# A change to a kernel

A Trainium2 kernel in raw Bass. Each change is traced through the code before it is run; then its result is given, and at the end why.

## The inputs

From the reference program:

~~~python
D_MODEL = 1024
BATCH = 1
SEQ = 1024
DEPTH = 2
GRID_W = 64
CTX_LEN = 256
N_EVEN = (DEPTH + 1) // 2
N_ODD = DEPTH // 2
N_MOD = 6
EPS = 1e-6
POOL_WINDOWS = (2, 4, 8, 16)
N_POOL = 4
POOL_GROUP = 3 * D_MODEL // 16
POOL_WIDTH = N_POOL * POOL_GROUP
FOURIER_WIDTH = D_MODEL // 4
AB_WIDTH = POOL_WIDTH + FOURIER_WIDTH
HEAD_DIM = 64
N_Q_HEADS = D_MODEL // 128
N_KV_HEADS = N_Q_HEADS // 4
GQA_GROUP = N_Q_HEADS // N_KV_HEADS
WINDOW = 128
BLOCK = 128
ROPE_THETA = 10000.0
RWKV_HEADS = D_MODEL // 128
RWKV_WIDTH = RWKV_HEADS * HEAD_DIM
DECAY_LORA = 64
AAA_LORA = 64
GATE_LORA = 128
GN_EPS = 64e-5
ATT_WIDTH = N_Q_HEADS * HEAD_DIM
KV_WIDTH = N_KV_HEADS * HEAD_DIM
CD_SIZES = (ATT_WIDTH, KV_WIDTH, KV_WIDTH, 3 * RWKV_WIDTH, DECAY_LORA, AAA_LORA, GATE_LORA)
CD_WIDTH = 2560
CD_OUT = ATT_WIDTH + RWKV_WIDTH
D_FF = 2816
kernel_name = 'hybrid_pool_fourier_swa_rwkv7_dit'
~~~

The reference program's inputs, by name, type and shape:

~~~text
x: float32 [1, 1024, 1024]
c: float32 [1, 1024]
ctx: float32 [1, 256, 1024]
c_ctx: float32 [1024]
ada_w: float32 [2, 1024, 6144]
ada_b: float32 [2, 6144]
norm1: float32 [2, 1024]
norm2: float32 [2, 1024]
ffn_up: float32 [2, 1024, 5632]
ffn_conv: float32 [2, 3, 5632]
ffn_down: float32 [2, 2816, 1024]
ab_w_in: float32 [1, 1024, 1024]
pool_w: float32 [1, 4, 192, 192]
pool_scale: float32 [1, 768]
fourier_w: float32 [1, 256, 256]
ab_w_out: float32 [1, 1024, 1024]
cd_w_in: float32 [1, 1024, 2560]
q_norm: float32 [1, 64]
k_norm: float32 [1, 64]
attn_sink: float32 [1, 8]
rwkv_conv: float32 [1, 3, 1536]
rwkv_w0: float32 [1, 2, 512]
rwkv_w2: float32 [1, 2, 64, 512]
rwkv_a0: float32 [1, 2, 512]
rwkv_a2: float32 [1, 2, 64, 512]
rwkv_k_k: float32 [1, 512]
rwkv_k_a: float32 [1, 512]
rwkv_r_k: float32 [1, 8, 64]
rwkv_lnx_w: float32 [1, 512]
rwkv_lnx_b: float32 [1, 512]
rwkv_g_up: float32 [1, 128, 512]
cd_w_out: float32 [1, 1024, 1024]
~~~

## The kernel

This version passes the check below. Parts that the changes do not touch are left out, as marked.

~~~python
import numpy as np
import concourse.bass as bass
from concourse import mybir
ALU = mybir.AluOpType
ACT = mybir.ActivationFunctionType
AX = mybir.AxisListType
F32 = mybir.dt.float32
F32R = mybir.dt.float32r
P = 128
D = 1024
KT = D // P
SEQ = 1024
CTX = 256
# ... lines 14 to 26 left out
class Chain:
    def __init__(self, eng, sem, base=0):
        self.eng, self.sem, self.n, self.base = eng, sem, 0, base
    def link(self, ins):
        ins.then_inc(self.sem, 1)
        self.n += 1
        self.eng.wait_ge(self.sem, self.n + self.base)
class Kernel:
    def __init__(self, nc, a, out):
# ... lines 36 to 38 left out
        self.sems = []
# ... lines 40 to 65 left out
        self.ps = nc.psum_tensor("ps", [P, 2, 4, 512], F32).__enter__()
    def place(self, name, shape, dt, at=None):
# ... lines 68 to 72 left out
    def sem(self, name):
        sem = self.nc.alloc_semaphore(name)
        self.sems.append(sem)
        return sem
    def phase_over(self):
        self.nc.clear_and_free_semaphores(self.sems)
        self.nc.all_engine_barrier(sem_only=True)
        self.sems = []
# ... lines 81 to 92 left out
class Weights:
# ... lines 94 to 107 left out
    def divide_one(self, pool, raw, slot, nth, turn, to=None):
        K = self.K
        hi, lo = to or (K.whi[:, slot, :], K.wlo[:, slot, :])
        pool.wait_ge(self.loaded[raw], 16 * (turn + 1))
# ... lines 112 to 116 left out
    mm = None
    w = slice(sub * P, (sub + 1) * P)
    for n, (wt, x) in enumerate([(K.whi, xhi), (K.whi, xlo), (K.wlo, xhi)]):
        for c, (at, width) in enumerate(cols):
# ... lines 121 to 132 left out
        mm = pe.matmul(bank[32 * j:32 * j + 32, :], K.cond[:, k, :], piece[:, i * 512:(i + 1) * 512],
                       start=k == 0, stop=k == KT - 1)
# ... lines 135 to 137 left out
        mm = pe.transpose(bank[:, b * P:(b + 1) * P], row[:, b * P:(b + 1) * P], K.eye[:, :])
# ... lines 139 to 146 left out
def gains_of(dve, K, n, conds=(0, 1)):
    part = 1 if n % 2 == 0 else 4
    g = K.S("norm").rearrange("p (n k) -> p n k", n=4)
    for c in conds:
        ins = dve.scalar_tensor_tensor(K.gs[:, n, :, c], K.mod[:, n // 2, part * KT:(part + 1) * KT, c],
                                       1.0, g[:, n, :], ALU.add, ALU.mult)
    return ins
class NormStream:
    CHUNKS = [(0, 512, 0), (512, 512, 0), (1024, 256, 1)]
# ... lines 156 to 168 left out
    def bank(self, c):
        return self.K.ps[:, c % 2, 3, :]
# ... lines 171 to 176 left out
        return sum(1 for i in range(8 * c + k) if i % 8 in self.POOL_KS)
    def by_dve(self, c, k):
        return 8 * c + k - self.pooled(c, k)
    def act_square(self, act, m):
# ... lines 181 to 183 left out
        to = self.acc[:, :] if m == 0 else self.sq[:, m % 2, :]
        act.activation(to, K.h[:, m, :], ACT.Square).then_inc(self.squared, 1)
# ... lines 186 to 190 left out
    def pe_sums(self, pe, c):
        at, w, _ = self.CHUNKS[c]
        pe.wait_ge(self.acc_done, KT - 1)
        if c >= 2:
            pe.wait_ge(self.scaled, 8 * (c - 1))
# ... lines 196 to 200 left out
        at, w, _ = self.CHUNKS[c]
# ... lines 202 to 205 left out
        at, w, _ = self.CHUNKS[c]
# ... lines 207 to 210 left out
        at, w, _ = self.CHUNKS[c]
# ... lines 212 to 217 left out
    def dve_scale(self, dve, c, k):
        at, w, _ = self.CHUNKS[c]
# ... lines 220 to 227 left out
        dve.scalar_tensor_tensor(self.t[:, i % self.RING, 0:w], self.K.h[:, k, at:at + w], self.gain(c, k),
                                 self.bank(c)[:, 0:w], ALU.mult, ALU.mult).then_inc(self.scaled, 1)
    def act_hi(self, act, c, k):
        at, w, _ = self.CHUNKS[c]
        i = 8 * c + k
        act.wait_ge(self.scaled, i + 1)
# ... lines 234 to 244 left out
        at, w, _ = self.CHUNKS[c]
# ... lines 246 to 250 left out
        at, w, _ = self.CHUNKS[c]
# ... lines 252 to 263 left out
        mm = pe.matmul(K.ps[:, slot, c, 0:width], wt[:, s, w], x[:, k, at:at + width],
                       start=start and n == 0, stop=stop and n == 2)
    return mm
class TokenNorm(NormStream):
# ... lines 268 to 280 left out
    def act_square(self, act, c, m):
        at, w, _ = self.CHUNKS[c]
# ... lines 283 to 289 left out
        to = self.accs[c % 2][:, 0:w] if m == 0 else self.sq[:, m % 2, 0:w]
        act.activation(to, self.K.h[:, m, at:at + w], ACT.Square).then_inc(self.squared, 1)
# ... lines 292 to 298 left out
    def pe_sums(self, pe, c):
        w = self.CHUNKS[c][1]
        pe.wait_ge(self.acc_done, (KT - 1) * (c + 1))
        if c >= 2:
            pe.wait_ge(self.scaled, KT * (c - 1))
# ... lines 304 to 319 left out
def start_phase(K):
# ... lines 321 to 351 left out
    with nc.Block() as block:
# ... lines 353 to 402 left out
        def _(act):
# ... lines 404 to 414 left out
            act.copy(row[:, :], K.ps[:, 0, 0, :]).then_inc(row_out, 1)
# ... lines 416 to 421 left out
            def evict(m):
                act.wait_ge(done, m + 1)
                z = bank_cols(K, m % 2)
                if m < 6:
                    act.copy(K.za[:, m, ZA_AT[0]:ZA_AT[0] + SEQ], z[:, 0:SEQ])
                    act.copy(K.za[:, m, ZA_AT[1]:ZA_AT[1] + CTX], z[:, SEQ:NT]).then_inc(stored, 1)
                else:
                    act.copy(K.zb[:, m - 6, :], z).then_inc(stored, 1)
            act.wait_ge(zeroed, 3)
            for m in range(KT):
                if m == 2:
                    for half in range(2):
                        act.wait_ge(g_done, half + 1)
                        act.copy(K.dft_g[:, half, :], K.ps[:, 1, 3, :]).then_inc(g_out, 1)
                evict(m)
                if m == 3:
                    act.wait_ge(piece_used, 16)
                    act.copy(row2[:, :], K.ps[:, 0, 3, :]).then_inc(row_out, 1)
                if m == 6:
                    act.wait_ge(piece_used, 32)
                    act.copy(row2[:, :], K.ps[:, 0, 3, :]).then_inc(row_out, 1)
# ... lines 443 to 561 left out
def add_gated(dve, K, layer, part, m, slot, segs):
    for c, (at, n) in enumerate(segs):
        ins = dve.scalar_tensor_tensor(K.h[:, m, at:at + n], bank_cols(K, slot)[:, at:at + n],
                                       K.part(layer, part, m, c), K.h[:, m, at:at + n], ALU.mult, ALU.add)
    return ins
class OutProduct:
# ... lines 568 to 573 left out
        self.chunks = self.norm.CHUNKS[0:n_chunks]
# ... lines 575 to 588 left out
        at = SEQ + (k % 2) * P
# ... lines 590 to 617 left out
    def round_y(self, act, c, k):
        at, w, _ = self.chunks[c]
# ... lines 620 to 622 left out
        act.copy(self.K.uhi[:, k, x], self.y[k][:, x]).then_inc(self.y_hi, 1)
    def split_y(self, dve, c, k):
        K = self.K
        at, w, _ = self.chunks[c]
# ... lines 627 to 631 left out
        at, w, _ = self.chunks[c]
# ... lines 633 to 656 left out
        for c, (at, w, cond) in enumerate(self.chunks):
# ... lines 658 to 694 left out
    for at, n in segs:
# ... lines 696 to 702 left out
class InProduct:
# ... lines 704 to 741 left out
        for c, (at, w) in enumerate(COLS[:2]):
# ... lines 743 to 764 left out
    def act(self, act):
# ... lines 766 to 778 left out
        for m in range(ZT + 1):
# ... lines 780 to 792 left out
            elif m == 18:
                act.activation(st[0:64, m % 3, :], z[0:64, :], ACT.Tanh)
                act.copy(st[64:128, m % 3, :], z[64:128, :]).then_inc(self.ready, 1)
            elif m == 19:
                act.activation(o, z, ACT.Sigmoid).then_inc(self.ready, 1)
            else:
                act.copy(o, z).then_inc(self.ready, 1)
# ... lines 800 to 841 left out
        at = 96 + (4 * e + r if r < 4 else 32 + 8 * e + 2 * (r - 4))
# ... lines 843 to 861 left out
def ffn_phase(K, tag, dram, layer, cols, segs, y_dram=None, out=None):
# ... lines 863 to 878 left out
    chunks = norm.CHUNKS[0:len(cols)]
# ... lines 880 to 883 left out
        at = tap0 + t * 44 + (q % 2) * FT + q // 2 + 2 * g
# ... lines 885 to 905 left out
    with nc.Block() as block:
        @block.sync
        def _(sp):
            proj.load(sp)
            W.load(sp)
            if out is not None:
# ... lines 912 to 915 left out
                sp.wait_ge(stored, 16 * KT * len(chunks))
# ... lines 917 to 920 left out
        def _(pool):
            all_ks = [(c, k) for c in range(len(cols)) for k in norm.POOL_KS]
            def up(g, par):
# ... lines 924 to 929 left out
                for q in range(4):
# ... lines 931 to 938 left out
                    turn = (2 * g if is_early(g) else 3 * g - 1) + q // 2
# ... lines 940 to 1068 left out
        def _(dve):
# ... lines 1070 to 1092 left out
            def down(g, par):
                for m in range(KT):
                    dve.wait_ge(down_done, 8 * g + m + 1)
                    if m == 1:
                        h = K.h[:, m, 0:SEQ].rearrange("p (b c) -> p b c", b=2)
                        ins = dve.scalar_tensor_tensor(h, K.ps[:, :, 3, :], K.part(layer, 5, m, 0), h, ALU.mult, ALU.add)
                        if ctx:
                            h = K.h[:, m, SEQ:NT]
                            ins = dve.scalar_tensor_tensor(h, K.ps[:, 1, 2, 0:CTX], K.part(layer, 5, m, 1), h, ALU.mult,
                                                           ALU.add)
                        ins.then_inc(added, 1)
# ... lines 1104 to 1124 left out
def pool_fourier_phase(K):
    nc, a = K.nc, K.a
    za, zb = K.za, K.zb
    HALF = SEQ // 2
# ... lines 1129 to 1145 left out
    yb_done, dve_own, ya_done, y_out, y_hi, y_split = [
        K.sem(f"mix_{x}") for x in ("yb", "dve_own", "ya", "y_out", "y_hi", "y_split")]
    outs = [(0, [0, 1]), (1, [0, 1, 2]), (2, [1, 2])]
    order = [6, 7] + list(range(6))
    with nc.Block() as block:
# ... lines 1151 to 1171 left out
        def _(pe):
# ... lines 1173 to 1216 left out
            for half in range(2):
                for o, ins in outs:
                    m = 3 * half + o
                    pe.wait_ge(y_out, max(2, m + 1))
# ... lines 1221 to 1228 left out
        def _(act):
            for t in range(NPQ):
                act.wait_ge(pq_done, t + 1)
                n = 256 if t == FT4 else 512
                act.copy(PQ[:, t, 0:n], K.ps[:, 1, t % 3, 0:n]).then_inc(pq_out, 1)
            for n, m in enumerate(order):
# ... lines 1235 to 1240 left out
                if m >= 6:
                    act.copy(even[:, m - 6, :], K.ps[:, 0, 2 * (m - 6), :])
                    act.copy(yt[:, HALF:HALF + 1], K.ps[:, 1, m - 6, CTX:CTX + 1])
                    act.copy(yt[:, SEQ:NT], K.ps[:, 1, m - 6, 0:CTX]).then_inc(y_out, 1)
                else:
                    act.activation(yt[:, :], bank_cols(K, m % 2), ACT.Identity,
                                   scale=K.S("pool_scale")[:, m:m + 1]).then_inc(y_out, 1)
        @block.vector
        def _(dve):
            for s, op in enumerate((ALU.add, ALU.subtract)):
                dve.tensor_tensor(fold[:, s, :, 1:HALF], zb[:, :, 1:HALF], zb[:, :, SEQ - 1:HALF:-1], op).then_inc(folded, 1)
# ... lines 1252 to 1254 left out
            for n, m in enumerate(order):
                dve.wait_ge(y_out, n + 1)
# ... lines 1257 to 1264 left out
def attention_phase(K):
# ... lines 1266 to 1269 left out
    at = [K.u_at]
# ... lines 1271 to 1275 left out
    X = buf("x", [P, NT + 2 * SEQ])
# ... lines 1277 to 1311 left out
    S = lambda n: K.sem("att_" + n)
# ... lines 1313 to 1317 left out
        S(x) for x in ("factor", "normed", "turned", "cos", "sin", "roped")]
# ... lines 1319 to 1321 left out
        S(x) for x in ("scored", "maxed", "topped", "exp", "ds", "es", "den", "rden")]
    p_turned, p_act, p_dve, pv_done, rs_done, y_done = [
        S(x) for x in ("p_turned", "p_act", "p_dve", "pv", "rs", "y")]
    stored = [S("stored0"), S("stored1")]
    CHUNKS = [(2, 0, 512), (2, SEQ, CTX), (0, 0, 512), (1, 0, 512), (2, 512, 512), (0, 512, 512), (1, 512, 512)]
# ... lines 1327 to 1330 left out
    bank = lambda n: K.ps[:, n // 4, n % 4, :]
# ... lines 1332 to 1341 left out
    def tiles(b):
        return keys(b) + [8, 9]
# ... lines 1344 to 1376 left out
    with nc.Block() as block:
# ... lines 1378 to 1406 left out
        def _(pool):
# ... lines 1408 to 1419 left out
            def low_of(c, blocks):
# ... lines 1421 to 1425 left out
                for hh in range(1 if c in (3, Q10B) else 2):
                    pool.wait_ge(q_hi, 2 * q_seq(c) + hh + 1)
                    src, dst = slice(64 * hh, 64 * hh + 64), slice(64 - 64 * hh, 128 - 64 * hh)
# ... lines 1429 to 1461 left out
        def _(pe):
# ... lines 1463 to 1477 left out
            def turn(c):
# ... lines 1479 to 1628 left out
        def _(act):
# ... lines 1630 to 1643 left out
            def high(c):
# ... lines 1645 to 1650 left out
                if x == 2:
                    act.copy(khi[:, g, col:col + w], X[:, r]).then_inc(k_hi, 1)
# ... lines 1653 to 1655 left out
                for hh in range(2):
                    q = slice(64 * hh, 64 * hh + 64)
                    act.copy(qs[q, 2 * x + hh, col:col + w], X[q, r]).then_inc(q_hi, 1)
# ... lines 1659 to 1675 left out
            def p_copy(b, j):
# ... lines 1677 to 1682 left out
                act.copy(pT[:, t % RING, :, :].rearrange("p h c -> p (h c)"), pt_ps(t)).then_inc(p_act, 1)
            def spread_out(b):
# ... lines 1685 to 1687 left out
                act.copy(rs[:, :], rs_ps).then_inc(rs_done, 1)
# ... lines 1689 to 1734 left out
        def _(dve):
# ... lines 1736 to 1752 left out
            def low_of(c):
# ... lines 1754 to 1760 left out
                for hh in ((1,) if c in (3, Q10B) else (0, 1)):
                    dve.wait_ge(q_hi, 2 * q_seq(c) + hh + 1)
                    src, dst = slice(64 * hh, 64 * hh + 64), slice(64 - 64 * hh, 128 - 64 * hh)
# ... lines 1764 to 1774 left out
            def maximum(b, h):
                g, i, s, n = b // NB, b % NB, b % 2, 4 * b + h
                dve.wait_ge(scored, n + 1)
                dve.reduce_max(mx[:, s, h:h + 1], s_ps(n)[:, 0:P * len(tiles(b))], AX.X).then_inc(maxed, 1)
# ... lines 1779 to 1849 left out
CL = 64
# ... lines 1851 to 1855 left out
TILES = PAIRS * TOK
RGROUPS = TILES // 2
LV = 5
NS = 3
GAP = 5
STAGES = 5 + 2 * LV
GN_EPS = 64e-5
class Rwkv:
    def __init__(self, K):
        self.K = K
        self.at, self.low = K.u_at, K.w_at
        keep, low = self.keep, self.low_keep
        self.AZ = K.place("rw_az", [P, NS, 4, P], F32, at=K.ring_at)
        self.PX = K.place("rw_px", [P, NS, 4, CL], F32, at=K.ring_at + 6144)
        self.M = K.place("rw_m", [P, NS, 4, CL], F32, at=K.ring_at + 12288)
        self.TS = low("ts", [P, NS, 22, CL])
        self.XT = low("xt", [P, NS, 4, CL])
        self.X = low("x", [P, NS, 2, P])
        self.TW = low("tw", [P, NS, 4, P])
        self.XT0 = keep("xt0", [P, NS, 4, CL])
        self.ar = keep("ar", [P, 3, 2, 2, 2, P])
# ... lines 1877 to 1880 left out
        self.HP = keep("HP", [P, 2, NC, CL])
# ... lines 1882 to 1886 left out
        self.S = keep("S", [P, 2, 2, CL])
# ... lines 1888 to 1895 left out
        self.cx = keep("cx", [P, 2, 256])
        self.e1 = keep("e1", [P, 2, 256])
        self.kk = keep("kk", [P, 256])
# ... lines 1899 to 1904 left out
        self.mask = keep("mask", [P, 3, 2, CL])
        self.level = keep("level", [P, 7, CL])
# ... lines 1907 to 1922 left out
        t = self.K.place("rw_" + name, shape, F32, at=self.low)
        self.low += -(-4 * int(np.prod(shape[1:])) // 32) * 32
        assert self.low <= self.K.u_at, name
        return t
def rwkv_phase(K):
    nc, a = K.nc, K.a
    R = Rwkv(K)
    TS, AZ, M, PX, TW, XT0, XT, X = R.TS, R.AZ, R.M, R.PX, R.TW, R.XT0, R.XT, R.X
    def sems(name, n=NS):
# ... lines 1932 to 1939 stand in the diff
    (const_in, tail_in, eyes, one_set, halves, b1_ready, b1_read, b2_ready, b2_read, s_init, sg_done, kk2_done,
     c_done, cx_done, e_done, pend_done, x_done, km_done, inv_done, akk_done, scaled, sum_done, bp_done,
     be_done, squared, inv_v_done, shifted, moved, move_out, read, read_out, fin, y_early_in) = [K.sem("rw_" + n) for n in (
         "const_in", "tail_in", "eyes", "one_set", "halves", "b1_ready", "b1_read", "b2_ready", "b2_read",
         "s_init", "sg_done", "kk2_done", "c_done", "cx_done", "e_done", "pend_done", "x_done", "km_done",
         "inv_done", "akk_done", "scaled", "sum_done", "bp_done", "be_done", "squared", "inv_v_done", "shifted",
         "moved", "move_out", "read", "read_out", "fin", "y_early_in")]
    both = [(c, hp) for hp in range(2) for c in range(2)]
    HALF = [slice(0, 64), slice(64, 128)]
# ... lines 1949 to 1958 left out
    def latents_upto(g):
        return sum(latent_group(x) for x in range(g + 1))
# ... lines 1961 to 1963 left out
    FIRST, DRAIN, LAST = -2 * GAP, 5 * TILES + 10, 5 * TILES + 33
    def tile_at(k, age):
        i = k // GAP - age
        return (i, k % GAP + GAP * age) if 0 <= i < TILES else None
    def follow(k):
        i, e = (k - 16) // GAP, (k - 16) % GAP
        return (i // TOK, 2 * (i % TOK) + e // 2) if k >= 16 and i < TILES and e in (0, 2) else None
    def trail(k):
# ... lines 1972 to 1974 left out
        i, e = (k - 1) // GAP - TOK, (k - 1) % GAP
# ... lines 1976 to 2004 left out
        return ([(0, NC - 2 + n)] if n < 2 else []) + ([(1, 4 + n)] if 4 + n < NC else [])
    LAST_STEPS = [x for k in range(DRAIN, LAST) for x in last_steps(k)]
    LAST_MOVES = [x for x in LAST_STEPS if x[1] < NC - 1]
    def uses_b1(k):
        return bool(b1_job(k) or [x for x in scans(k) if x[2] < NC - 1 or latent(ORDER[direction(x[0], x[1])][x[2] // 2])])
    def turn_at(k):
        for age in range(NS):
            x = tile_at(k, age)
            if x is not None and 3 <= x[1] < 3 + 2 * LV and x[1] % 2:
# ... lines 2014 to 2021 stand in the diff
    def direction(which, p):
        return p % 2 if which == 0 else 1 - p % 2
# ... lines 2024 to 2042 stand in the diff
    def spread_read(g):
        return b1_after(slot_of(g, SPREAD))
    def sums_read(g):
        return b2_after(slot_of(g, SUMS))
    def bonus_read(g):
        return b1_after(slot_of(g, BONUS))
    def gate_read(g):
        while not latent_group(g):
            g -= 1
# ... lines 2052 to 2062 left out
    BETA, KAPPA, VALUE, BR, KA, KR = 0, 4, 8, 10, 14, 18
    def at(kind, h, d):
        return kind + 2 * d + h
# ... lines 2066 to 2073 left out
    def bank(s, b):
        return K.ps[:, s // 2, 2 * (s % 2) + b, :]
    def banks(s):
        return K.ps[:, s // 2, 2 * (s % 2):2 * (s % 2) + 2, :]
    B1, B2 = K.ps[:, 1, 2, :], K.ps[:, 1, 3, :]
    def units(ap):
        return ap.rearrange("p (h d) c -> p h d c", h=2)
    def over_heads(m):
        return m.rearrange("p (o d) c -> p o d c", o=1).to_broadcast([P, 2, 2, CL])
    def both_ways(x):
        return x.rearrange("p (o c) -> p o c", o=1).to_broadcast([P, 2, 256])
    def y_turns(s, turn):
        return sum(latent(token_tile(i)) for i in range(s, s + NS * turn, NS))
    SIDE = [slice(0, 64), slice(64, 128)]
    with nc.Block() as engines:
        @engines.sync
        def _(sp):
# ... lines 2091 to 2111 left out
            for g in range(RGROUPS):
                if g + 2 < RGROUPS:
                    sp.wait_ge(be_done, g + 1)
                    sp.wait_ge(bp_done, latents_upto(g))
                    if g:
                        sp.wait_ge(b2_read, gate_read(g))
                    load(g + 2)
                if g + 3 < RGROUPS:
                    i = 2 * g + 1
                    sp.wait_ge(turned[i % NS], i // NS + 1)
# ... lines 2122 to 2132 left out
            while done < 4 * PAIRS:
                p, j = done // 4, done % 4 + 1
                if done == 4 * PAIRS - 4:
                    i = TILES - 1
                    sp.wait_ge(o_out[i % NS], i // NS + 1)
                    sp.wait_ge(o_done[(i - 1) % NS], (i - 1) // NS + 1)
# ... lines 2139 to 2148 left out
        def _(pool):
# ... lines 2150 to 2157 left out
            pool.memset(R.one[:, 0, 0::CL], 0.0).then_inc(one_set, 1)
            pool.memset(R.one[:, 1, CL - 1::CL], 0.0).then_inc(one_set, 1)
# ... lines 2160 to 2163 left out
            for k in range(FIRST, LAST):
                g, r = prep(k)
                if g is not None and r == SUMS:
                    pool.wait_ge(b2_read, sums_read(g))
                    pool.tensor_tensor(R.inv[:, :], R.ss[:, :], R.expo[:, :], ALU.pow).then_inc(inv_done, 1)
                t = tail_at(k, 1)
                if t is not None:
                    n = tails_before(*t)
                    pool.wait_ge(b2_read, var_read(n))
                    pool.tensor_tensor(R.inv_v[:, :], R.sv[:, :], R.expo[:, :], ALU.pow).then_inc(inv_v_done, 1)
        @engines.tensor
        def _(pe):
# ... lines 2176 to 2186 left out
            def background(k):
                g, r = prep(k)
                if uses_b1(k):
                    pe.wait_ge(b1_read, B1_USED[k])
                    if lora_before(k) is not None:
                        pe.wait_ge(b2_read, b2_after(lora_before(k)))
                    for which, p, n in scans(k):
# ... lines 2194 to 2198 left out
                        pe.wait_ge(o_out[i % NS], i // NS + 1)
# ... lines 2200 to 2224 left out
            def last_scans(k):
                if k == DRAIN:
                    pe.wait_ge(b1_read, B1_USED[DRAIN])
                    for i in range(TILES - NS, TILES):
                        pe.wait_ge(o_out[i % NS], i // NS + 1)
                        pe.wait_ge(y_out[i % NS], y_turns(i % NS, i // NS + 1))
# ... lines 2231 to 2247 left out
            def rows(k):
                g, r = prep(k)
                if uses_b2(k):
                    pe.wait_ge(b2_read, b2_rows(k))
                    if g is not None and r in LORA:
# ... lines 2253 to 2256 left out
                        for part, side in ((0, 0), (1, 1), (0, 1), (1, 0)):
                            to = (B2[:, 0:256], B1[:, 256:512])[part]
                            mm = pe.matmul(to[SIDE[side], :], R.mats[SIDE[part], g // 5, way, 64 * side:64 * side + 64],
                                           R.wal[SIDE[part], g % 2, :], start=True, stop=True)
                    if g is not None and r == SUMS:
                        pe.wait_ge(kk2_done, g + 1)
                        pe.wait_ge(one_set, 8)
                        for tl in range(2):
                            mm = pe.matmul(B2[:, 2 * tl:2 * tl + 2], R.kk2[:, tl * P:(tl + 1) * P], R.heads[:, :],
                                           start=True, stop=True)
                    t = tail_at(k, 1)
                    if t is not None:
                        pe.wait_ge(squared, tails_before(*t) + 1)
                        for tl in range(2):
                            mm = pe.matmul(B2[:, 8 + 2 * tl:10 + 2 * tl], R.sq[:, tl * P:(tl + 1) * P], R.heads[:, :],
                                           start=True, stop=True)
                    if g is not None and r == GATE and latent_group(g):
                        n = sum(1 for x in range(g % 2, g + 1, 2) if latent_group(x))
                        pe.wait_ge(gl_in[g % 2], 16 * n)
                        mm = pe.matmul(B2[:, 0:256], R.mats[:, g // 5, 2, :], R.gl[:, g % 2, :], start=True, stop=True)
                    mm.then_inc(b2_ready, 1)
            def tile_step(k, age):
                i, n = tile_at(k, age)
                s, turn, t = i % NS, i // NS, token_tile(i)
                g, tl = i // 2, t % 2
                b0, b1 = bank(s, 0), bank(s, 1)
                ar = R.ar[:, g % 3, tl]
                def toks(c):
                    return slice(tl * P + 64 * c, tl * P + 64 * c + 64)
                if n == 0:
                    if turn:
                        pe.wait_ge(o_out[s], turn)
                        pe.wait_ge(y_out[s], y_turns(s, turn))
# ... lines 2290 to 2292 left out
                    flat = banks(s).rearrange("p b c -> p (b c)")
                    for d in range(2):
                        pe.transpose(flat[:, d * P:(d + 1) * P], ar[:, d, 0, :], K.eye[:, :])
                        for kind, src in enumerate((R.beta, R.kappa)):
                            pe.transpose(flat[:, 256 * (1 + kind) + d * P:256 * (1 + kind) + (d + 1) * P],
                                         src[:, g % 3, d, tl * P:(tl + 1) * P], K.eye[:, :])
                    mm = pe.transpose(flat[:, 768:896], R.v[:, g % 3, tl * P:(tl + 1) * P], K.eye[:, :])
                    mm.then_inc(turned[s], 1)
                elif n == 1:
# ... lines 2302 to 2318 stand in the diff
                    j = (n - 3) // 2
                    if j == 0:
                        pe.wait_ge(m_out[s], turn + 1)
                    else:
                        pe.wait_ge(xt_out[s], LV * turn + j)
                    xt = XT if j else XT0
                    for h in range(2):
                        for c in range(2):
                            for d in range(2):
# ... lines 2328 to 2334 stand in the diff
                    mm.then_inc(b2_ready, 1)
                elif n < 3 + 2 * LV:
                    j = (n - 4) // 2
                    pe.wait_ge(b2_read, x_read(i, j))
                    pe.wait_ge(p_out[s], LV * turn + j + 1)
# ... lines 2340 to 2363 stand in the diff
                    for d in range(2):
                        for c, hp in both:
# ... lines 2366 to 2379 stand in the diff
                            for c, hp in both:
# ... lines 2381 to 2387 stand in the diff
                for what in PE_ORDER[k % 10]:
                    if what in AGES:
                        if tile_at(k, AGES.index(what)) is not None:
                            tile_step(k, AGES.index(what))
                    elif what == "b":
                        background(k)
                    else:
                        rows(k)
            for k in range(DRAIN, LAST):
# ... lines 2397 to 2400 left out
        def _(act):
# ... lines 2402 to 2413 left out
            def lora(k):
                g, r = prep(k)
                if g is not None and r in LORA:
# ... lines 2417 to 2422 left out
                    act.wait_ge(b2_ready, b2_after(k))
                    act.activation(R.sg[:, way, :], B2[:, 0:256], ACT.Tanh, bias=R.der[:, p, way:way + 1], scale=0.5)
                    act.activation(R.ta[:, way, :], B1[:, 256:512], ACT.Tanh, bias=R.der[:, p, 2 + way:3 + way],
                                   scale=0.5).then_inc(b2_read, 1)
                    act.wait_ge(b2_read, b2_after(k))
                    act.activation(R.sg[:, way, :], R.sg[:, way, :], ACT.Copy, bias=0.5, scale=0.5).then_inc(sg_done, 1)
            def sums(k):
                g, r = prep(k)
                t = tail_at(k, 1)
                if g is not None and r == SUMS or t is not None:
                    act.wait_ge(b2_ready, b2_after(k))
                    if t is not None:
# ... lines 2435 to 2438 left out
                        ins = act.activation(R.sv[:, :], B2[:, 8:12], ACT.Identity, bias=R.geps[:, 0:1], scale=1.0 / 64)
                    if g is not None and r == SUMS:
                        ins = act.activation(R.ss[:, :], B2[:, 0:4], ACT.Identity, bias=K.epsc[:, 0:1])
                    ins.then_inc(b2_read, 1)
            def keys(k):
                g, r = prep(k)
                if g is not None and r == LORA[1]:
                    p = g // 5
                    if g:
                        act.wait_ge(scaled, 3 * g)
# ... lines 2449 to 2451 left out
            def decays(k):
                g, r = prep(k)
                if g is not None and r == 4:
                    p = g // 5
                    at = group_cols(g) // CL
                    act.wait_ge(cx_done, g + 1)
                    act.activation(R.cx[:, :, :], R.cx[:, :, :], ACT.Exp, scale=-DECAY).then_inc(e_done, 1)
                    act.activation(R.e1[:, :, :], R.c[:, :, :], ACT.Exp, scale=-DECAY).then_inc(e_done, 1)
                    act.activation(R.pend[:, p % 2, 0, at:at + 4], R.c[:, 0, CL - 1::CL], ACT.Exp, scale=-DECAY)
                    act.activation(R.pend[:, p % 2, 1, at:at + 4], R.c[:, 1, 0::CL], ACT.Exp,
# ... lines 2462 to 2464 left out
            def gates(k):
                g, r = prep(k)
                if g is not None and r == GATE and latent_group(g):
                    at = group_cols(g)
                    act.wait_ge(b2_ready, b2_after(k))
# ... lines 2470 to 2472 left out
                    act.copy(R.gate[:, p % 2, at:at + 256], B2[:, 0:256]).then_inc(b2_read, 1)
# ... lines 2474 to 2478 left out
                    act.activation(R.sq[:, :], R.yc[:, n % 2, :], ACT.Square).then_inc(squared, 1)
            def tile_step(k, age):
                i, n = tile_at(k, age)
                s, turn, t = i % NS, i // NS, token_tile(i)
                b0, b1 = bank(s, 0), bank(s, 1)
                if n == 0:
                    act.wait_ge(turned[s], turn + 1)
                    act.copy(AZ[:, s, :, 0:64].rearrange("p (h d) c -> p d h c", d=2),
                             b0[:, 0:256].rearrange("p (d h c) -> p d h c", d=2, h=2))
# ... lines 2488 to 2494 stand in the diff
                    act.wait_ge(sq_done[s], LV * turn + j + 1)
# ... lines 2496 to 2503 stand in the diff
                elif n == 4 + 2 * LV and latent(t):
                    act.wait_ge(o_out[s], turn + 1)
                    p = i // TOK
                    if p:
                        j = i % TOK // 2
                        if j:
                            act.wait_ge(b1_read, centre_read(tails_before(p - 1, j)))
                    act.copy(R.Y[:, t * P:(t + 1) * P].rearrange("p (c x) -> p c x", c=2),
                             banks(s)[:, :, 384:448]).then_inc(y_out[s], 1)
            for k in range(FIRST, DRAIN):
                for what in ACT_ORDER[k % 10]:
                    if what in AGES:
                        if tile_at(k, AGES.index(what)) is not None:
# ... lines 2517 to 2535 left out
        def _(dve):
            eye = K.eye2[:, :].rearrange("p (o c) -> p o c", o=1).to_broadcast([P, NS * 4, CL])
            for x in (M, XT0):
                ins = dve.tensor_copy(x[:, :, :, :].rearrange("p s u c -> p (s u) c"), eye)
            ins.then_inc(eyes, 1)
            def background(k):
                g, r = prep(k)
                for which, x in ((0, follow(k)), (1, trail(k))):
                    if x is not None and x[1] == 0:
                        d = direction(which, x[0])
                        i = TOK * x[0] + ORDER[x[0] % 2].index(ORDER[d][0])
                        dve.wait_ge(o_out[i % NS], i // NS + 1)
# ... lines 2548 to 2553 left out
                for which, p, n in scans(k):
# ... lines 2555 to 2557 left out
                    if n < NC - 1:
                        dve.wait_ge(o_out[i % NS], i // NS + 1)
                        ins = dve.scalar_tensor_tensor(R.S[:, which, (n + 1) % 2, :], B1[:, which * 64:which * 64 + 64],
                                                 R.pend[:, p % 2, d, c:c + 1], R.HP[:, d, c, :], ALU.mult, ALU.add)
                for which, p, n in scans(k):
# ... lines 2563 to 2565 left out
                    if latent(t):
                        dve.wait_ge(y_out[i % NS], y_turns(i % NS, i // NS + 1))
                        y = R.Y[:, c * CL:(c + 1) * CL]
                        ins = dve.tensor_tensor(y, y, B1[:, 128 + which * 64:192 + which * 64], ALU.add)
                b = B1[:, 256:512]
                if g is not None and r == SPREAD:
                    ins = dve.scalar_tensor_tensor(R.kk[:, :], R.k_in[:, g % 2, :], R.vec[:, g // 5, 4:5], b, ALU.mult,
                                                   ALU.mult)
                if g is not None and r == BONUS and latent_group(g):
                    at = group_cols(g)
                    dve.wait_ge(v_in[g % 3], 16 * (g // 3 + 1))
                    ins = dve.tensor_tensor(R.bonus[:, g // 5 % 2, at:at + 256], b, R.v[:, g % 3, :], ALU.mult)
                t = tail_at(k, 0)
                if t is not None:
# ... lines 2580 to 2585 left out
                    ins = dve.scalar_tensor_tensor(R.yc[:, n % 2, :], b, -1.0 / 64, R.Y[:, at:at + 256], ALU.mult, ALU.add)
                t = tail_at(k, 2)
                if t is not None:
# ... lines 2589 to 2591 left out
                    ins = dve.scalar_tensor_tensor(R.z[:, n % 2, :], R.yc[:, n % 2, :], R.vec[:, p, 7:8], b, ALU.mult, ALU.mult)
                ins.then_inc(b1_read, 1)
            def last_scans(k):
                for which, n in last_steps(k):
# ... lines 2596 to 2606 left out
                    y = R.Y[:, c * CL:(c + 1) * CL]
                    dve.tensor_tensor(y, y, bank(1, n % 2)[:, 0:64] if which else bank(2, 1)[:, 0:64],
                                      ALU.add).then_inc(read_out, 1)
            def finish(k):
# ... lines 2611 to 2620 left out
                dve.wait_ge(b2_read, gate_read(5 * p + t[1]))
                dve.tensor_tensor(z, z, R.gate[:, p % 2, at:at + 256], ALU.mult).then_inc(fin, 1)
            def prepare(k):
# ... lines 2624 to 2636 left out
                if r == 3:
                    dve.wait_ge(c_done, 2 * g + 2)
                    dve.tensor_tensor(R.cx[:, :, :], R.c[:, :, :], R.sg[:, :, :], ALU.subtract).then_inc(cx_done, 1)
                    dve.wait_ge(x_done, g + 1)
                    dve.tensor_tensor(R.km[:, :, :], R.km[:, :, :], both_ways(R.k_in[:, b, :]), ALU.mult).then_inc(km_done, 1)
                if r == 4:
                    dve.wait_ge(b1_read, spread_read(g))
                    dve.wait_ge(x_done, g + 1)
                    dve.scalar_tensor_tensor(R.ta[:, :, :], R.ta[:, :, :], 1.0, both_ways(R.kk[:, :]), ALU.add,
                                             ALU.mult).then_inc(akk_done, 1)
                tiles = lambda x: x.rearrange("p d (t c) -> p t d c", t=2)
                if r == 5:
                    dve.wait_ge(e_done, 3 * g + 1)
                    if g >= 3:
# ... lines 2651 to 2658 stand in the diff
                if r == 6:
                    dve.wait_ge(r_in[b], 16 * (g // 2 + 1))
                    dve.tensor_tensor(R.ar[:, g % 3, :, :, 1, :], tiles(R.e1[:, :, :]), tiles(both_ways(R.r_in[:, b, :])),
                                      ALU.mult).then_inc(scaled, 1)
                    if latent_group(g):
                        n = latents_upto(g)
                        dve.tensor_tensor(R.bp[:, :], R.km[:, 0, :], R.km[:, 1, :], ALU.add).then_inc(sum_done, 1)
                        dve.wait_ge(sum_done, n)
                        dve.scalar_tensor_tensor(R.bp[:, :], R.r_in[:, b, :], R.vec[:, p, 6:7], R.bp[:, :], ALU.mult,
# ... lines 2668 to 2672 left out
            def tile_step(k, age):
                i, n = tile_at(k, age)
                s, turn, t = i % NS, i // NS, token_tile(i)
                b0, b1 = bank(s, 0), bank(s, 1)
                if n == 1:
                    dve.wait_ge(pairs[s], turn + 1)
                    dve.wait_ge(tail_in, 32)
                    dve.tensor_tensor(TS[:, s, BR:BR + 12, :].rearrange("p (q h) c -> p h q c", h=2),
                                      banks(s)[:, :, 128:512].rearrange("p h (q c) -> p h q c", c=CL),
                                      R.mask[:, :, :, :].rearrange("p (o k) d c -> p o (k d) c", o=1)
                                      .to_broadcast([P, 2, 6, CL]), ALU.mult).then_inc(masked[s], 1)
                    dve.copy_predicated(units(XT0[:, s]), over_heads(R.level[:, 0:2, :]).bitcast(mybir.dt.uint32),
                                        banks(s)[:, :, 0:128].rearrange("p h (d c) -> p h d c", d=2)
                                        ).then_inc(xt0_out[s], 1)
                elif n == 2:
                    dve.wait_ge(crossed[s], turn + 1)
                    dve.copy_predicated(units(M[:, s]), over_heads(R.mask[:, 1, ::-1, :]).bitcast(mybir.dt.uint32),
                                        banks(s)[:, :, 0:P].rearrange("p h (d c) -> p h d c", d=2)).then_inc(m_out[s], 1)
                elif 3 <= n < 3 + 2 * LV and n % 2 == 1:
                    j = (n - 3) // 2
                    dve.wait_ge(p_done[s], LV * turn + j + 1)
                    dve.tensor_tensor(PX[:, s].rearrange("p (b h) c -> p b h c", b=2),
                                      banks(s)[:, :, 0:128].rearrange("p b (h c) -> p b h c", h=2),
                                      R.level[:, 2 + j, :].rearrange("p (o q c) -> p o q c", o=1, q=1)
                                      .to_broadcast([P, 2, 2, CL]), ALU.mult).then_inc(p_out[s], 1)
                elif n == 4 + 2 * LV:
                    c0, p, g = 2 * t, i // TOK, i // 2
                    gq = banks(s)[:, :, 0:256].rearrange("p c (d x) -> p d c x", d=2)
                    hp = banks(s)[:, :, 256:384].rearrange("p c (d x) -> p d c x", d=2)
                    dve.wait_ge(o_done[s], turn + 1)
# ... lines 2703 to 2706 left out
                    ins = dve.tensor_tensor(R.HP[:, :, c0:c0 + 2, :], hp,
                                            R.pend[:, p % 2, :, c0:c0 + 2].rearrange("p d (c o) -> p d c o", o=1)
                                            .to_broadcast([P, 2, 2, 64]), ALU.mult)
                    if latent(t):
                        ins = dve.tensor_tensor(
# ... lines 2712 to 2714 left out
                    ins.then_inc(o_out[s], 1)
# ... lines 2716 to 2740 left out
def build(nc, a, out):
# ... lines 2742 to 2750 left out
    for f in phases[:STOP]:
        f()
        if K.sems:
# ... lines 2754 to 2826 left out
def _constants(arr, f):
# ... lines 2828 to 2845 left out
    src, dst = (np.arange(P) % CL)[:, None], np.arange(CL)[None, :]
# ... lines 2847 to 2849 left out
        before = src < dst if way == 0 else src > dst
# ... lines 2851 to 2881 left out
~~~

## The check

Each version is built for the chip and then run in the instruction-level simulator with its race detector on. The run must end, and the outputs must be finite and agree with the reference within bounds. A version can fail by a data race, a semaphore race, a deadlock, NaN or inf, wrong values, a read of memory that it has not written, or a refusal by the build. The simulator fills memory that was never written with NaN and refuses most reads of bytes that still belong to an earlier tile.

## Change 1, to the kernel above

~~~diff
--- before.py
+++ after.py
@@ -1932,8 +1932,8 @@
         return [K.sem(f"rw_{name}{s}") for s in range(n)]
     turned, tm_out, pairs, masked, xt0_out, crossed, m_out = [sems(n) for n in (
         "turned", "tm_out", "pairs", "masked", "xt0_out", "crossed", "m_out")]
-    p_done, p_out, sq_done, xt_out, w_done, w_out, o_done, o_out, y_out = [sems(n) for n in (
-        "p_done", "p_out", "sq_done", "xt_out", "w_done", "w_out", "o_done", "o_out", "y_out")]
+    p_done, p_out, sq_done, xt_out, z_done, z_out, w_done, w_out, o_done, o_out, y_out = [sems(n) for n in (
+        "p_done", "p_out", "sq_done", "xt_out", "z_done", "z_out", "w_done", "w_out", "o_done", "o_out", "y_out")]
     kwa_in, r_in, gl_in = [sems(n, 2) for n in ("kwa_in", "r_in", "gl_in")]
     v_in = sems("v_in", 3)
     stored = sems("stored", 2)
@@ -2014,8 +2014,6 @@
                 return x
         return None
     ZSTEP = 8
-    def z_at(k):
-        return any(x is not None and x[1] == ZSTEP for x in [tile_at(k, age) for age in range(NS)])
     def uses_b2(k):
         g, r = prep(k)
         return g is not None and (r in LORA or r == SUMS or r == GATE and latent_group(g)) or tail_at(k, 1) is not None
@@ -2024,19 +2022,17 @@
     B1_USED, B2_USED = {}, {}
     for k in range(FIRST, LAST):
         B1_USED[k] = sum(uses_b1(x) for x in range(FIRST, k))
-        B2_USED[k] = sum(uses_b2(x) + z_at(x) + (turn_at(x) is not None) for x in range(FIRST, k))
+        B2_USED[k] = sum(uses_b2(x) + (turn_at(x) is not None) for x in range(FIRST, k))
     def start_slot(which, p):
         return (50 * p + 16, 0) if which == 0 else (50 * (p + 1) + 1, 1)
     def b1_after(k):
         return B1_USED[k] + 1
-    def b2_turn(k):
-        return B2_USED[k] + z_at(k)
     def b2_rows(k):
-        return b2_turn(k) + (turn_at(k) is not None)
+        return B2_USED[k] + (turn_at(k) is not None)
     def b2_after(k):
         return b2_rows(k) + uses_b2(k)
     def x_read(i, j):
-        return b2_turn(GAP * i + 3 + 2 * j) + 1
+        return B2_USED[GAP * i + 3 + 2 * j] + 1
     def lora_before(k):
         slots = [slot_of(g, r) for g in range(RGROUPS) for r in LORA]
         return max([x for x in slots if x < k], default=None)
@@ -2302,17 +2298,18 @@
                     pe.wait_ge(tm_out[s], turn + 1)
                     for kind, src in enumerate((R.beta, R.kappa)):
                         for d in range(2):
+                            halves_of = ar[:, d, :, :].rearrange("p m (c x) -> p (m c) x", c=2)
                             for c, hp in both:
                                 to = bank(s, hp)[HALF[c], kind * 256:(kind + 1) * 256].rearrange("p (m d x) -> p d m x", m=2, d=2)
-                                mm = pe.matmul(to[:, d], src[HALF[hp], g % 3, d, toks(c)], ar[HALF[hp], d, :, HALF[c]],
-                                               start=True, stop=True)
+                                mm = pe.matmul(to[:, d], src[HALF[hp], g % 3, d, toks(c)],
+                                               halves_of[HALF[hp], c ^ d:3 + c:2 + c - (c ^ d), :], start=True, stop=True)
                     mm.then_inc(pairs[s], 1)
                 elif n == 2:
                     pe.wait_ge(masked[s], turn + 1)
                     pe.wait_ge(xt0_out[s], turn + 1)
                     for d in range(2):
                         for c, hp in both:
-                            mm = pe.matmul(bank(s, hp)[HALF[c], d * CL:(d + 1) * CL], ar[HALF[hp], d, 0, HALF[c]],
+                            mm = pe.matmul(bank(s, hp)[HALF[c], d * CL:(d + 1) * CL], ar[HALF[hp], d, 0, HALF[c ^ d]],
                                            R.beta[HALF[hp], g % 3, d, toks(c)], start=True, stop=True)
                     mm.then_inc(crossed[s], 1)
                 elif n < 3 + 2 * LV and n % 2 == 1:
@@ -2328,7 +2325,7 @@
                                 mm = pe.matmul(bank(s, c)[HALF[d], h * CL:(h + 1) * CL], M[HALF[c], s, 2 * h + d, :],
                                                xt[HALF[c], s, 2 * h + d, :], start=True, stop=True)
                     mm.then_inc(p_done[s], 1)
-                    pe.wait_ge(b2_read, b2_turn(k))
+                    pe.wait_ge(b2_read, B2_USED[k])
                     for h in range(2):
                         mm = pe.transpose(B2[:, 256 + h * P:256 + (h + 1) * P],
                                           xt[:, s, 2 * h:2 * h + 2, :].rearrange("p d c -> p (d c)"), K.eye[:, :])
@@ -2340,24 +2337,25 @@
                     for h in range(2):
                         for d in range(2):
                             for c in range(2):
-                                mm = pe.matmul(bank(s, d)[HALF[c], P + h * CL:P + (h + 1) * CL],
+                                to = c ^ d if j == LV - 1 else c
+                                mm = pe.matmul(bank(s, d)[HALF[to], P + h * CL:P + (h + 1) * CL],
                                                X[HALF[d], s, h, c * CL:(c + 1) * CL], PX[HALF[d], s, 2 * c + h, :],
                                                start=True, stop=True)
                     mm.then_inc(sq_done[s], 1)
                     if n == ZSTEP:
-                        pe.wait_ge(b2_read, B2_USED[k])
                         for h, d in HD:
                             for c in range(2):
-                                mm = pe.matmul(B2[HALF[c], (2 * h + d) * CL:(2 * h + d + 1) * CL],
+                                mm = pe.matmul(bank(s, c)[HALF[c ^ d], 384 + h * CL:384 + (h + 1) * CL],
                                                TS[HALF[c], s, at(KA, h, d), :], TS[HALF[c], s, VALUE + h, :],
                                                start=True, stop=True)
-                        mm.then_inc(b2_ready, 1)
+                        mm.then_inc(z_done[s], 1)
                 elif n == 3 + 2 * LV:
                     pe.wait_ge(xt_out[s], LV * (turn + 1))
+                    pe.wait_ge(z_out[s], turn + 1)
                     for h, d in HD:
                         for c in range(2):
-                            mm = pe.matmul(bank(s, h)[HALF[c], d * P:(d + 1) * P], XT[HALF[c], s, 2 * h + d, :],
-                                           AZ[HALF[c], s, 2 * h + d, :], start=True, stop=True)
+                            mm = pe.matmul(bank(s, d)[HALF[c], h * P:(h + 1) * P], XT[HALF[c ^ d], s, 2 * h + d, :],
+                                           AZ[HALF[c ^ d], s, 2 * h + d, :], start=True, stop=True)
                     mm.then_inc(w_done[s], 1)
                 else:
                     pe.wait_ge(w_out[s], turn + 1)
@@ -2366,14 +2364,14 @@
                             gq = bank(s, c)[HALF[hp], d * P:(d + 1) * P]
                             to, x = (gq, BR + 1) if latent(t) else (gq[:, 0:CL], 1)
                             to = to.rearrange("p (k c) -> p k c", c=CL)
-                            mm = pe.matmul(to, TW[HALF[c], s, 2 * hp + d, 0:64],
+                            mm = pe.matmul(to, TW[HALF[c], s, 2 * d + hp, 0:64],
                                            TS[HALF[c], s, at(BETA, hp, d):at(BETA, hp, d) + x:BR, :], start=True, stop=True)
                         for c, hp in both:
                             pe.matmul(bank(s, c)[HALF[hp], 256 + d * CL:256 + (d + 1) * CL], TS[HALF[c], s, at(KAPPA, hp, d), :],
                                       TS[HALF[c], s, VALUE + hp, :], start=True, stop=False)
                         for c, hp in both:
                             mm = pe.matmul(bank(s, c)[HALF[hp], 256 + d * CL:256 + (d + 1) * CL],
-                                           TS[HALF[c], s, at(BETA, hp, d), :], TW[HALF[c], s, 2 * hp + d, 64:128],
+                                           TS[HALF[c], s, at(BETA, hp, d), :], TW[HALF[c], s, 2 * d + hp, 64:128],
                                            start=False, stop=True)
                     if latent(t):
                         for d in range(2):
@@ -2381,7 +2379,7 @@
                                 pe.matmul(bank(s, c)[HALF[hp], 384:448], TS[HALF[c], s, VALUE + hp, :],
                                           TS[HALF[c], s, at(KR, hp, d), :], start=d == 0, stop=False)
                             for c, hp in both:
-                                mm = pe.matmul(bank(s, c)[HALF[hp], 384:448], TW[HALF[c], s, 2 * hp + d, 64:128],
+                                mm = pe.matmul(bank(s, c)[HALF[hp], 384:448], TW[HALF[c], s, 2 * d + hp, 64:128],
                                                TS[HALF[c], s, at(BR, hp, d), :], start=False, stop=d == 1)
                     mm.then_inc(o_done[s], 1)
             for k in range(FIRST, DRAIN):
@@ -2488,7 +2486,7 @@
                     act.copy(TS[:, s, 0:10, :].rearrange("p k c -> p (k c)"),
                              banks(s).rearrange("p b c -> p (b c)")[:, 256:896]).then_inc(tm_out[s], 1)
                 elif 3 <= n < 3 + 2 * LV and n % 2 == 1:
-                    act.wait_ge(b2_ready, b2_turn(k) + 1)
+                    act.wait_ge(b2_ready, B2_USED[k] + 1)
                     act.copy(X[:, s].rearrange("p h c -> p (h c)"), B2[:, 256:512]).then_inc(b2_read, 1)
                 elif 3 < n < 3 + 2 * LV:
                     j = (n - 4) // 2
@@ -2496,8 +2494,12 @@
                     act.copy(XT[:, s].rearrange("p (h d) c -> p d h c", d=2),
                              banks(s)[:, :, P:2 * P].rearrange("p d (h c) -> p d h c", h=2)).then_inc(xt_out[s], 1)
                     if n == ZSTEP:
-                        act.wait_ge(b2_ready, B2_USED[k] + 1)
-                        act.copy(AZ[:, s, :, 64:128], B2[:, 0:256].rearrange("p (u c) -> p u c", c=CL)).then_inc(b2_read, 1)
+                        act.wait_ge(z_done[s], turn + 1)
+                        for q in range(2):
+                            z = banks(s)[HALF[q], ::-1 if q else 1, 384:512]
+                            ins = act.copy(AZ[HALF[q], s, :, 64:128].rearrange("p (h d) c -> p d h c", d=2),
+                                           z.rearrange("p d (h c) -> p d h c", h=2))
+                        ins.then_inc(z_out[s], 1)
                 elif n == 3 + 2 * LV:
                     act.wait_ge(w_done[s], turn + 1)
                     act.copy(TW[:, s].rearrange("p (b i) c -> p b (i c)", b=2), banks(s)[:, :, 0:256]).then_inc(w_out[s], 1)
@@ -2651,8 +2653,12 @@
                         i = 2 * (g - 3) + 1
                         for x in (i - 1, i):
                             dve.wait_ge(o_out[x % NS], x // NS + 1)
-                    dve.tensor_tensor(R.ar[:, g % 3, :, :, 0, :], tiles(R.cx[:, :, :]), tiles(both_ways(R.kk[:, :])),
-                                      ALU.mult).then_inc(scaled, 1)
+                    chunks = lambda x: x.rearrange("p t (c x) -> p t c x", c=2)
+                    pairs_of = lambda x: x.rearrange("p (t c x) -> p t c x", t=2, c=2)
+                    for d in range(2):
+                        ins = dve.tensor_tensor(chunks(R.ar[:, g % 3, :, d, 0, :])[:, :, ::-1 if d else 1, :],
+                                                pairs_of(R.cx[:, d, :]), pairs_of(R.kk[:, :]), ALU.mult)
+                    ins.then_inc(scaled, 1)
                     dve.wait_ge(e_done, 3 * g + 3)
                     dve.wait_ge(km_done, g + 1)
                     dve.tensor_tensor(R.kappa[:, g % 3], R.km[:, :, :], R.c[:, :, :], ALU.mult).then_inc(scaled, 1)
~~~

### Trace

1. The hunks, in order.
- Semaphores: `z_done` and `z_out` are added, three each.
- `z_at` and `b2_turn` are removed; the B2 counts lose the Z turn.
- PE n==1: the moving operand becomes `halves_of[..., c ^ d:3 + c:2 + c - (c ^ d), :]`. PE n==2: the stationary half becomes `HALF[c ^ d]`.
- PE odd steps: the wait becomes `B2_USED[k]`.
- PE even steps: the last square writes half `c ^ d`. Z goes to `bank(s, c)[HALF[c ^ d], 384 + h*64...]` with `z_done`.
- PE n==13: W goes to `bank(s, d)`, columns `h*P`, reading `HALF[c ^ d]` of XT and AZ, after a wait on `z_out`.
- PE n==14: TW index becomes `2*d + hp`.
- ACT: the odd-step wait, and the Z copy in two half-partition copies.
- DVE r==5: the first `scaled` product becomes two, writing `R.ar[:, g%3, :, d, 0, :]` with its chunk halves swapped for d=1.

2. Meaning of the layout. `R.ar` is `[P, 3, 2, 2, 2, P]`: (group, tile tl, d, m, token). m=0 is alpha (cx*kk), m=1 is r (e1*r). After the change alpha for d=1 has its chunks swapped: slot half q holds chunk q^d. At n==0 `pe.transpose(flat[:, d*P...], ar[:, d, 0, :])` puts slot half q on partitions HALF[q]; so AZ's alpha, at `AZ[HALF[q], s, 2h+d, 0:64]`, holds chunk q^d, and chunk c lies in HALF[c^d].

3. n==1 slices. `halves_of` is (m c) = 4 entries: 0,1 are alpha slots, 2,3 are r slots. Alpha chunk c is at slot c^d, r chunk c at 2+c. The step is 2+c-(c^d).
- d=0: c=0 gives 0:3:2 → 0,2. c=1 gives 1:4:2 → 1,3.
- d=1: c=0 gives 1:3:1 → 1,2. c=1 gives 0:4:3 → 0,3.
All have two entries and are right. `ar[:, d, :, :]` is contiguous over (m x), so "p m (c x) -> p (m c) x" merges with one step of 64. The output `to[:, d]` is `[64, 2, 64]`, matching the moving shape `[64, 2, 64]`. Does stop 4 or 3 exceed the axis? The size is 4, so no.

4. n==2: lhsT = `ar[HALF[hp], d, 0, HALF[c ^ d]]`, alpha of chunk c. Output bank, half c and columns are unchanged, so M keeps its chunk-c layout.

5. Square at j=LV-1=4, n=12. Output for chunk c goes to `HALF[c ^ d]` in `bank(s, d)`, columns 128+h*64. For each (d, h), c = 0,1 cover both halves. ACT's copy moves partition to partition: XT[HALF[q], 2h+d] holds chunk q^d. At n==13 `XT[HALF[c ^ d], s, 2h+d]` is chunk c. Is XT read elsewhere with the old layout? The odd steps reading `xt = XT if j else XT0` have j up to 4 (n=11), and their source is squares j=0..3, unswapped. Does the transpose of B2 happen after n=12? n=13 takes the `3+2*LV` branch, since `n < 3 + 2*LV` fails. Closed.
Row groups: stationary X at HALF[d], moving PX at HALF[d]; the output partition start is 0 or 64, legal. The matmul for (d, c) has row tile d and bank d, so each bank sees one row tile, as before.

6. Z at n==8. Output is `bank(s, c)[HALF[c ^ d], 384+h*64 ...]`. For one (c, h), d=0 and d=1 fill both halves. The operands lie at row HALF[c], so bank c has row tile c only within Z. Is another row tile writing bank c just before? The square at j=2 writes `bank(s, d)` from row tile d; bank 0 thus gets row tile 0, bank 1 row tile 1. The p product writes `bank(s, c)` from HALF[c]. These agree.

7. Are columns 384:512 free at n=8? n==1 fills 0:512 of each bank with the pairs; DVE reads `banks(s)[:, :, 128:512]` (`masked`), which PE waits for at n==2. Squares use 128:256, p uses 0:128, W uses 0:256. The later 384:448 y write at n==14 follows `w_out`. ACT copies Z at its n==8 step and W at n==13, so `w_out` follows the Z read in ACT order; moreover PE waits for `z_out` at n==13. Turn reuse: n==0 of the next turn writes 0:896 flat after `o_out`, which lies beyond. Closed.

8. PSUM bank sharing between engines. PE's Z writes go into banks of slot s right after the square. ACT waits `sq_done` LV*turn+j+1 and then reads `banks(s)[:, :, P:2*P]` of the same two banks. `mm.then_inc(sq_done)` precedes the Z matmuls on PE with nothing between them now: formerly Z wrote B2, in another bank. So ACT's XT copy can read bank(s,0) and bank(s,1), all 128 partitions, while PE is writing Z at columns 384:512 of those banks. Does a line order them? `act.wait_ge(sq_done[s], LV * turn + j + 1)` passes once the last square matmul completes; Z matmuls follow at once on the PE queue. The PE waits for nothing between: the old `pe.wait_ge(b2_read, B2_USED[k])` is gone and did not concern ACT's XT copy in any case. The Trainium skill's PSUM page says two engines touching one bank and quadrant at the same time raise `PSUM_COLLISION`, even at disjoint columns.

9. Does the code elsewhere rely on such overlaps? At n==1 DVE does `masked` then `copy_predicated`, and PE waits for both `masked` and `xt0_out`. At n==2 M's read is released by `m_out` before p writes. At odd steps the p product is read by DVE on `p_done`, and the next PE write into the bank waits `p_out`. The square is read by ACT, and the next write waits `xt_out`. So every bank write by PE in the printed code is ordered behind the other engine's reads of that bank; the Z block alone is not.

10. Reverse question: does the Z write start before ACT's read could, so that it escapes? The eight Z matmuls are issued after the eight squares; ACT's wait passes on the eighth square's completion, while Z is still streaming. The order is open on any schedule. DVE does not touch these banks then: its n=8 has no branch, and its n=9 waits `p_done`.

11. The rest of Z. AZ gets `z = banks(s)[HALF[q], ::-1 if q else 1, 384:512]`. For q=0 the index `1` is the integer 1, not a full slice: Python parses the subscript item `::-1 if q else 1` as a slice whose step is `-1 if q else 1`, hence `::1`. So the shape is `[64, 2, 128]` both ways. Chunk c, direction d lie in bank c at half q=c^d, so for half q, direction d is in bank q^d: q=0 has bank=d, q=1 reversed. Right.

12. W at n==13: bank d, columns h*P; row HALF[c^d], out HALF[c]. Bank d now gets row tiles c^d = 0 and 1 both, where the output half differs: (row q, column q^d). In one bank, row tiles 0 and 1 write different partition halves, hence different quadrants. The old code had row c and column c in bank h, with both row tiles in one bank in different quadrants as well. TW[2d+h] through "p (b i) c" with b=d matches n==14's `2 * d + hp`.

13. DVE r==5: two products, `then_inc` only on the second, count kept at one. DVE is in order, but does the increment cover the first? ScalarE/VectorE queues are strict FIFO, and the second instruction completes after the first. Output `[:, :, ::-1]` on chunks is a negative step over a middle dim; shapes `[P,2,2,64]` agree. `o_out` waits are kept.

14. B2 counts: PE, ACT and `b2_rows` all drop the Z turn alike. Closed.

15. Weighing. The layout algebra holds throughout. The fault is at n==8: ACT's XT copy of banks(s), released by `sq_done`, is unordered against PE's Z writes into those same banks. It recurs in every tile from the first. Columns are disjoint, so values would survive in a byte-only view; the check counts a PSUM bank conflict as a race. The forecast is a data race.

Verdict before the run: it fails with a data race (chance of passing: 14 in 100).

### Result

The version failed with a data race.

~~~text
PsumBankConflict: PSUM bank conflict (core 0): Activation READ(ps) and the earlier PE WRITE(ps) both use PSUM bank 0, partitions 0-31, and nothing orders them: the earlier instruction is PE instruction #8682 and engine Activation is only synchronized with PE instructions through #8677.
Prior Instruction I-11828 :  PE Matmult out=[dt.float32@ps_set+448:[[4096, 64], [1, 64]]] in=[dt.float32@rw_ts_11240_set+576:[[4224, 64], [1, 64]], dt.float32@rw_ts_11240_set+960:[[4224, 64], [1, 64]]] start_tensor_calc=True stop_tensor_calc=True tile_size=(64, 64) tile_position=(0, 0) 
Current Instruction I-21658 : ACT TensorCopy wait:S[rw_sq_done0]>=3 out=[dt.float32@rw_xt_11241_set:[[768, 128], [64, 2], [128, 2], [1, 64]]] in=[dt.float32@ps_set+128:[[4096, 128], [512, 2], [1, 128]]]  update:S[rw_xt_out0]++1
~~~

## Trying a fix

Step 8 names it: ACT's read, released by `rw_sq_done0` >= 3 (PE #8677), meets Z matmul #8682 in bank 0. A repair can order ACT behind `z_done`, and also put the Z reads before `xt_out`, which releases the n==9 product into those banks.

~~~diff
--- before.py
+++ after.py
@@ -2492,6 +2492,4 @@
                     j = (n - 4) // 2
                     act.wait_ge(sq_done[s], LV * turn + j + 1)
-                    act.copy(XT[:, s].rearrange("p (h d) c -> p d h c", d=2),
-                             banks(s)[:, :, P:2 * P].rearrange("p d (h c) -> p d h c", h=2)).then_inc(xt_out[s], 1)
                     if n == ZSTEP:
                         act.wait_ge(z_done[s], turn + 1)
@@ -2501,4 +2499,6 @@
                                            z.rearrange("p d (h c) -> p d h c", h=2))
                         ins.then_inc(z_out[s], 1)
+                    act.copy(XT[:, s].rearrange("p (h d) c -> p d h c", d=2),
+                             banks(s)[:, :, P:2 * P].rearrange("p d (h c) -> p d h c", h=2)).then_inc(xt_out[s], 1)
                 elif n == 3 + 2 * LV:
                     act.wait_ge(w_done[s], turn + 1)
~~~

At n==8 every ACT read of the two banks now follows `z_done`, and the `xt_out` increment follows the Z copies in ACT order, so PE's wait at n==9 covers them. PE issues Z with no wait after the squares, so no new cycle arises, and all counts stay. The remaining risk is a fault in the new layout or in a left-out line that this race hid; the traced algebra makes that the smaller chance. Chance of passing: 85 in 100.

The patched version passed the check.

The run confirms that the patched version has no reported race and keeps the right values; it was not run on a chip. No run tested the n=9 order alone. The patch cures the fault. It gives up the overlap of the XT copy with the Z matmuls. The n=13 wait on `z_out` is implied by `xt_out`, as it was before the patch, since the last `xt_out` of the turn follows the Z copies in ACT order.

## Why change 1 failed

The deciding rule comes from the Trainium skill's PSUM page and the message: two engines may not use one bank and quadrant together, even at disjoint columns. Before the change Z went to `B2`, another bank, so no order against the XT copy was needed. On a chip, accesses that overlap raise `PSUM_COLLISION` and give mostly wrong read data.

The trace in hindsight. Step 8 decided it. Step 9 does not look at one pair: the n=9 p product against ACT's Z copies. The n=9 p product waits on `xt_out`, which ACT raises before its Z copies in the failing version, and then writes columns 0:128 of the same banks; `z_out` was awaited only at n=13. The trace did not look at this pair, which is read from the code and not reported by the message. It is open by the waits named here alone; the contents of `PE_ORDER` and `ACT_ORDER` are in left-out lines, and with them waits of other steps order the two in every turn. The patched version also orders the two by placing the Z copies before the `xt_out` increment. Step 11 says "the index `1` is the integer 1, not a full slice"; it is the step of a slice, as the same step goes on to say. The patched version keeps the swapped layout, the B2 counts and the slices, so those doubts close in the simulator.

To carry over. When a matmul result moves into a PSUM bank that another engine is draining, check by bank and quadrant, not by column, that the write is ordered against other engines' accesses there, and that the new read is ordered against other engines' later accesses there.
